# A change to a kernel

A Trainium2 kernel in raw Bass. Each change is traced through the code before it is run; then its result is given, and at the end why.

## The inputs

From the reference program:

~~~python
D_MODEL = 1024
BATCH = 1
SEQ = 256
DEPTH = 1
CHUNK = 64
D_CONV = D_MODEL
CONV_WIDTH = 31
D_SGU = D_MODEL
SGU_BLOCK = 128
SGU_GROUPS = 8
SGU_GROUP_DIM = D_SGU // SGU_GROUPS
D_IN = 2 * D_CONV + 2 * D_SGU + 2 * D_MODEL
SPLITS = (D_CONV, 2 * D_CONV, 2 * D_CONV + 2 * D_SGU, 2 * D_CONV + 2 * D_SGU + D_MODEL)
N_EXPERTS = 32
TOP_K = 4
D_EXPERT = D_MODEL
SWIGLU_LIMIT = 7.0
SWIGLU_ALPHA = 1.702
MOE_BLOCK = 128
LN_EPS = 1e-5
DEEPNORM_ALPHA = float((2 * DEPTH) ** 0.25)
DEEPNORM_BETA = float((8 * DEPTH) ** -0.25)
DEPTH_2 = 2
N_MIXERS = 2
N_POOL_LAYERS = (DEPTH_2 + 1) // 2
N_GDN_LAYERS = DEPTH_2 // 2
PLE_DIM = 256
D_FF = 4 * D_MODEL
POOL_WINDOWS = (2, 4, 8, 16)
N_POOL_GROUPS = len(POOL_WINDOWS)
POOL_GROUP = D_MODEL // N_POOL_GROUPS
GDN_HEADS = 8
GDN_HEAD_DIM = 128
GDN_KEY_DIM = GDN_HEADS * GDN_HEAD_DIM
GDN_VAL_DIM = GDN_HEADS * GDN_HEAD_DIM
GDN_CONV_DIM = 2 * GDN_KEY_DIM + GDN_VAL_DIM
CONV_WIDTH_2 = 4
RMS_EPS = 1e-6
L2_EPS = 1e-6
def setup_inputs(seed=0):
    out = dict(first_inputs(seed))
    for name, value in second_inputs(seed + 1).items():
        if name != "x":
            out[name + "_2"] = value
    return out
def setup_inputs(seed=0):
    import zlib
    import numpy as np
    out = dict(_drawn_inputs(seed))
    spreads = {}
    factors = {'b_mod': 4.473,
     'b_in': 8.0,
     'conv_b': 8.0,
     'ln_a_g': 8.0,
     'ln_a_b': 33.121,
     'b_a': 23.851,
     'ln_v_g': 8.0,
     'ln_v_b': 38.342,
     'b_s': 7.676,
     'b_b': 25.721,
     'b_out': 8.0,
     'b_router': 22.125,
     'b_gu': 8.0,
     'b_dn': 8.0,
     'post2_b': 3.048,
     'pool_b_2': 4.198,
     'gdn_norm_w_2': 25.824,
     'ple_gate_b_2': 8.0}
    for name, (base, spread) in spreads.items():
        noise = np.random.default_rng([zlib.crc32(name.encode()), seed]).standard_normal(out[name].shape)
        drawn = base * np.exp(spread * noise) if base else spread * noise
        out[name] = __import__('jax').numpy.asarray(drawn.astype(out[name].dtype))
    for name, factor in factors.items():
        out[name] = (out[name] * factor).astype(out[name].dtype)
    return out
~~~

## The kernel

This version passes the check below. Parts that the changes do not touch are left out, as marked.

~~~python
from contextlib import ExitStack
import concourse.bass as bass
from concourse import mybir
F32 = mybir.dt.float32
F32R = mybir.dt.float32r
BF16 = mybir.dt.bfloat16
I32 = mybir.dt.int32
ALU = mybir.AluOpType
ACT = mybir.ActivationFunctionType
AX = mybir.AxisListType
P = 128
BANKS = 8
# ... lines 13 to 29 left out
def build(nc, A, out):
    S, D = A["x"].shape[1], A["x"].shape[2]
    NT = S // P
# ... lines 33 to 36 left out
    NE = A["w_router"].shape[2]
# ... lines 38 to 50 left out
    with ctx:
        def sb(name, shape, dt=F32):
            return ctx.enter_context(nc.sbuf_tensor(name, shape, dt))
        def sem(name):
            return ctx.enter_context(nc.semaphore(name))
# ... lines 56 to 69 left out
        before = sb("before", [P, P])
# ... lines 71 to 94 left out
        gateT = sb("gateT", [NE, S])
# ... lines 96 to 102 left out
        banks = [ctx.enter_context(nc.psum_tensor(f"bank{i}", [P, BANK], F32)) for i in range(BANKS)]
# ... lines 104 to 246 left out
        def split_unit(eng, i, part):
            raw = ring[:, i % RING2, :, :]
            if part == "high":
                eng.wait_ge(w_full[i % RING2], landed_count(PRE + i))
                eng.wait_ge(w_used, PRE + NU * NE + max(i - SPLITS + 1, 0))
                nc.scalar.activation(unit_high(i), raw, ACT.Copy).then_inc(w_high, 1)
# ... lines 253 to 264 left out
        def split_early(eng, i, part):
            n = split_unit_of[i]
            raw = slot_area[slot_of(n)].rearrange("p (k n) -> p k n", n=BANK)
            if part == "high":
# ... lines 269 to 275 left out
                nc.scalar.activation(part_high(i), raw, ACT.Copy).then_inc(early_high, 1)
# ... lines 277 to 294 left out
        def group(name, n, align=None):
            while align is not None and total[0] % BANKS != align:
# ... lines 297 to 299 left out
        for name, n in (("cols", 1), ("mod1", 1), ("mod1T", 1), ("hT", 4), ("a_gate", 4), ("a_val", 4), ("wsT", 2),
                        ("mod2", 2), ("v", 4), ("u", 4), ("mod2T", 2), ("g_a", 4), ("g_b", 4), ("mix", 4),
                        ("w_b", 4), ("convT", 4), ("yaT", 4), ("w_a", 4), ("gates_bc", 4), ("w_out", 4), ("h2T", 4),
                        ("router", 1), ("h2_tok", 4), ("pos", 1), ("gateT", 1)):
            group(name, n, align=first_group["convT"] % BANKS if name == "yaT" else None)
# ... lines 305 to 309 left out
        for i in range(2):
# ... lines 311 to 349 left out
            group(f"xT_{i}", 4)
# ... lines 351 to 353 left out
        def G(name, i=0):
            return first_group[name] + i
        def bank(g):
            return banks[g % BANKS]
        used, at = {}, [0] * BANKS
# ... lines 359 to 366 left out
        sizes["gateT"], sizes["convT"] = 1, 4
        for name in names:
            for g in range(first_group[name], first_group[name] + sizes[name]):
                at[g % BANKS] += 1
                used[g] = at[g % BANKS]
        bank_full = [sem(f"bank_full{i}") for i in range(BANKS)]
        bank_free = [sem(f"bank_free{i}") for i in range(BANKS)]
        def claim(pe, g):
            if used[g] > 1:
                pe.wait_ge(bank_free[g % BANKS], used[g] - 1)
        def full(eng, g):
            eng.wait_ge(bank_full[g % BANKS], used[g])
        def emptied(eng, g):
            eng.wait_ge(bank_free[g % BANKS], used[g])
        def fills(ins, g):
            ins.then_inc(bank_full[g % BANKS], 1)
        def empties(ins, g):
            ins.then_inc(bank_free[g % BANKS], 1)
# ... lines 385 to 395 left out
        ws_in = sem("ws_in")
        rows_in = sem("rows_in")
        bc_in = sem("bc_in")
        bc_used = sem("bc_used")
        b_out_in, b_out_used = sem("b_out_in"), sem("b_out_used")
        b_s_in = sem("b_s_in")
        g1_ready = sem("g1_ready")
        late_in = sem("late_in")
        consts = sem("consts")
        pool_step = sem("pool_step")
        dve_step = sem("dve_step")
        act_step = sem("act_step")
        conv_step = sem("conv_step")
        mix_biased = sem("mix_biased")
        cond_ready = sem("cond_ready")
        wsT_ready = sem("wsT_ready")
        mod1_ready = sem("mod1_ready")
        hid_ready = sem("hid_ready")
        mod2_ready = sem("mod2_ready")
        xn_ready = sem("xn_ready")
        conv_ready = sem("conv_ready")
        v_ready = sem("v_ready")
        m_ready, m_high, m_low = sem("m_ready"), sem("m_high"), sem("m_low")
        ya_high, ya_low = sem("ya_high"), sem("ya_low")
        bias_high, bias_rest = sem("bias_high"), sem("bias_rest")
        route_ready = sem("route_ready")
        bgu_ready = sem("bgu_ready")
        order_ready = sem("order_ready")
        areas_free = sem("areas_free")
        moe_pe, moe_dve, moe_act = sem("moe_pe"), sem("moe_dve"), sem("moe_act")
        over_pe, over_dve, over_act = sem("over_pe"), sem("over_dve"), sem("over_act")
        diag_ready = sem("diag_ready")
# ... lines 428 to 433 stand in the diff
        gate_biased = sem("gate_biased")
        ffn_in = sem("ffn_in")
        ple_in = sem("ple_in")
        windows_ready = sem("windows_ready")
        x_ready = sem("x_ready")
        cpad_ready = sem("cpad_ready")
        silu_ready = sem("silu_ready")
        conv4_ready = sem("conv4_ready")
        gdn_dve = sem("gdn_dve")
        gdn_act = sem("gdn_act")
        u_ready = sem("u_ready")
        next_ready, g_row_exp = sem("next_ready"), sem("g_row_exp")
        pe_mark = sem("pe_mark")
        out_done = sem("out_done")
        COL, c0 = {}, 0
        for name, n in (("c", ND), ("b_mod", 48), ("b_in", 48), ("conv_b", ND), ("ln_a_g", ND), ("ln_a_b", ND),
                        ("b_a", ND), ("b_b", ND), ("b_out", ND),
                        ("gdn_conv", 3 * ND * GTAPS), ("conv_w", TAPS * ND)):
            COL[name] = c0
            c0 += n
        assert c0 <= BANK
        packs = area[:, 10 * 2048:10 * 2048 + 5 * P].rearrange("p (k n) -> p k n", n=P)
        PACK_ROWS = (128, 3 * ND, 96, 128, TAPS * ND - 128)
        b_s_bc = area[:, 10 * 2048 + 1024:11 * 2048].rearrange("p (g i) -> p g i", i=P)
        ws_raw, wsT = half(9, 0), half(9, 1)
        mod_row = area[:, 9 * 2048:9 * 2048 + 1024].rearrange("p (r n) -> p r n", n=BANK)
        row8 = area[0:1, 10 * 2048:10 * 2048 + D]
        def col(name, i):
            return cols[:, COL[name] + i:COL[name] + i + 1]
        def rows(v):
            return v.rearrange("(r n) -> r n", n=P)
        window = apad[:, :, :].rearrange("p m t -> p (m t)")[:, 0:len(WINDOWS) * 3 * P]\
            .rearrange("p (g b t) -> p g b t", g=len(WINDOWS), b=3)
        pool_scale_bc, pool_b_bc = a(9)[:, D:2 * D], a(7)[:, D:2 * D]
        pool_w = a(2).rearrange("p (g k d) -> p g k d", g=4, k=2)
# ... lines 469 to 508 left out
        bgu_parts = w7[0:96, 1024:2048].bitcast(BF16)
        bgu_raw = a(3)[0:96, :]
        bgu_split = a(4)[0:96, 1024:2048].bitcast(BF16)
# ... lines 512 to 516 left out
        s_ = {n: sm[:, i, :, :] for i, n in enumerate(
            ("b", "al", "abs", "sp", "gl", "beta", "g", "last", "eg", "kd", "ssq", "ssk", "sso", "ea", "t0"))}
# ... lines 519 to 531 left out
                else:
                    _, blocks = b
                    eng.wait_ge(self.over_sem, blocks * self.over_len + (self.over_base + self.over[step]))
            def started(self, eng, where, less=0):
                g, j, _ = where
                eng.wait_ge(self.sem, g * self.per + (self.base + self.first[j] - less))
            def over_done(self, eng, blocks):
                eng.wait_ge(self.over_sem, blocks * self.over_len + self.over_base)
            def step(self, ins, b):
                ins.then_inc(self.sem if isinstance(b, int) else self.over_sem, 1)
        PE = Steps(moe_pe, over_pe, (PE_MAIN, PE_MAIN), PE_OVER, 3)
        DV = Steps(moe_dve, over_dve, (DVE_FIRST, DVE_MAIN), DVE_OVER, 2)
        AC = Steps(moe_act, over_act, (ACT_FIRST, ACT_SECOND), ACT_OVER, 3, over_base=1)
        def experts(eng, steps, overflow, last_block):
            me = [eng.engine]
            head = {eng.engine: 0} if steps is PE else None
            blocks_done = nc.alloc_registers(f"blocks_{nc.next_id()}", engines=me)
            nc.regs_mov(blocks_done, 0)
            with nc.Fori(0, NE // EG, engines=me, head_slot=head) as g:
                for j in range(EG):
                    n_tok = eng.value_load(counts[0:1, bass.ds(g * EG + j, 1)], min_val=0, max_val=S)
                    turn = f"turn_{nc.next_id()}"
                    at_block = nc.alloc_registers(f"{turn}_b", engines=me)
                    nc.regs_mov(at_block, 1)
                    nc.br(turn, engines=me)
                    with nc.body(turn, valid_engines=me):
                        b = nc.snap(at_block, min_val=1, max_val=NBLK - 1)
                        with eng.If(n_tok - b * BLK > 0):
                            overflow((g, j, (b, nc.snap(blocks_done, min_val=0, max_val=S))))
                            nc.regs_alu(blocks_done, blocks_done, 1, op=ALU.add)
                        with eng.Else():
                            nc.regs_mov(at_block, NBLK)
                        nc.regs_alu(at_block, at_block, 1, op=ALU.add)
# ... lines 565 to 571 stand in the diff
            def load(n):
                s = slot_of(n)
                if n >= PRE + RING2:
                    sp.wait_ge(w_split, n - PRE - RING2 + 1)
                elif n >= PRE:
                    sp.wait_ge(w_used, PRE + NU * (NE - 1) + s + 1)
                else:
                    if slot_freed[n]:
                        kind, count = slot_freed[n]
                        sp.wait_ge(w_used if kind == "used" else early_split, count)
                    if s == RING:
                        sp.wait_ge(areas_free, 1)
                    elif s == RING + 4:
                        sp.wait_ge(w_used, used_at[first_unit["g_b_0"] + 1])
                dst = slot_area[s]
                if len(stream[n][1].shape) == 3:
                    dst = dst.rearrange("p (k n) -> p k n", n=BANK)
                sp.dma_start(dst, stream[n][1]).then_inc(w_full[s], 16)
            drawn = {e: e for e in range(EG)}
            def expert_source(u, at):
                if at not in drawn:
                    if at == EG:
                        sp.wait_ge(order_ready, 1)
                    drawn[at] = sp.value_load(turns_of[0:1, at:at + 1], min_val=0, max_val=NE - 1)
                w = A["w_gu"] if u < NGU else A["w_dn"]
                w = w[0, bass.ds(drawn[at], 1), :, :]
                if u < NGU:
                    return w[:, P * u:P * (u + 1), :].rearrange("o p n -> p (o n)")
                v = DN_ORDER[u - NGU]
                return w[:, 2 * P * v:2 * P * (v + 1), :].rearrange("o (p k) n -> p (o k n)", k=2)
            r = 0
            for v in (A["b_a"][0], A["b_b"][0], A["b_out"][0]):
                sp.dma_start(packs[r:r + ND, 1, :], rows(v)).then_inc(packs_in, 16)
                r += ND
            cw = A["conv_w"][0].rearrange("j (m n) -> (j m) n", n=P)
            for dst, src in ((packs[0:96, 2, :], A["gdn_conv_2"][0].rearrange("j (m n) -> (j m) n", n=P)),
                             (packs[0:P, 3, :], cw[0:P, :]), (packs[0:PACK_ROWS[4], 4, :], cw[P:TAPS * ND, :])):
                sp.dma_start(dst, src).then_inc(packs_in, 16)
            for n in range(PRE):
                load(n)
                if n == first_unit["a_val_0"] + 1:
                    full(sp, G("mod1T"))
                    sp.dma_start(ws_raw, A["w_s"][0].rearrange("g i j -> i g j")).then_inc(ws_in, 16)
                    emptied(sp, G("cols"))
                    sp.dma_start(b_s_bc.rearrange("p g i -> p (g i)"),
                                 A["b_s"][0].rearrange("(o g) i -> o (g i)", o=1).to_broadcast([P, D]))\
                        .then_inc(b_s_in, 16)
                    sp.dma_start(w_router[:, :, :], A["w_router"][0].rearrange("(k p) e -> p k e", p=P))\
                        .then_inc(rows_in, 16)
                    sp.dma_start(router_bc[:, :], A["b_router"][0:1, :].to_broadcast([P, NE])).then_inc(rows_in, 16)
            for n, (e, u) in enumerate(load_order):
                s = expert_slot(e % EG, u)
                if n >= ER:
                    sp.wait_ge(w_used, PRE + use_order(e - (EG if u in TWICE else 1), u) + 1)
                elif s < RING + 2:
                    sp.wait_ge(w_used, held[s][1])
                elif s == RING + 2:
                    sp.wait_ge(w_used, PRE)
                elif s == RING + 3:
                    emptied(sp, G("w_out", 3))
                elif s == RING + 4:
# ... lines 633 to 639 stand in the diff
            sp.dma_start(ple_proj[0], A["ple_proj_2"][0].rearrange("(k p) n -> p k n", p=P)).then_inc(ple_in, 16)
            for n in range(PRE, len(stream)):
                load(n)
            for t in range(NT):
                sp.wait_ge(x_ready, 4 * NT + t + 1)
                sp.dma_start(out[0, t * P:(t + 1) * P, :], x_tok[:, t, :]).then_inc(out_done, 16)
            sp.wait_ge(out_done, 16 * NT)
        @block.gpsimd
        def _(pool):
            n = [0]
            def link(ins):
                n[0] += 1
                ins.then_inc(pool_step, 1)
                pool.wait_ge(pool_step, n[0])
            def masked(t, pattern, base, cm, op, fill):
                link(nc.gpsimd.affine_select(out=t, in_=t, compare_op=op, fill=fill, base=base,
                                             pattern=pattern, channel_multiplier=cm))
            link(nc.gpsimd.memset(ident[:, :], 0.0))
            masked(ident[:, :], [[-1, P]], 0, 1, ALU.not_equal, 1.0)
            link(nc.gpsimd.memset(ones[:, :], 1.0))
            link(nc.gpsimd.memset(minus_half[:, :], -0.5))
            nc.gpsimd.memset(apad[:, :, 0:PADC], 0.0).then_inc(consts, 1)
            roots = [0]
            def inverse_root(t):
                roots[0] += 1
                pool.wait_ge(root_asked, roots[0])
                nc.gpsimd.tensor_tensor(t, t, minus_half[:, 0:t.shape[1]], ALU.pow).then_inc(root_given, 1)
            def norm_root():
                inverse_root(rstd[:, :])
            norm_root()
            link(nc.gpsimd.memset(before[:, :], 1.0))
            masked(before[:, :], [[1, P]], 0, -1, ALU.is_gt, 0.0)
# ... lines 672 to 724 left out
            nc.gpsimd.tensor_tensor(bgu_raw, bgu_raw, bgu_split, ALU.subtract).then_inc(bias_rest, 1)
            third = slice(2 * NE, 3 * NE)
            pool.wait_ge(bias_high, 2)
            nc.gpsimd.tensor_tensor(bgu_raw[third, :], bgu_raw[third, :], bgu_tmp[third, :], ALU.subtract)\
                .then_inc(bias_rest, 1)
            pool.wait_ge(bias_rest, 2)
            for t in (0, 0, 1):
                inverse_root(rstd[:, t:t + 1])
            load_norm(2)
            inverse_root(rstd[:, 1:2])
            pool.wait_ge(conv_ready, 1)
            pool.wait_ge(bgu_ready, 1)
            full(pool, G("gates_bc", 3))
            for gi, w in enumerate(WINDOWS):
                near, far = window[:, gi, 0:2, :], window[:, gi, 2, :]
                link(nc.gpsimd.memset(window[:, gi, :, :], 1.0 / w))
                masked(near, [[0, 2], [1, P]], 0, -1, ALU.is_ge, 0.0)
                masked(near, [[0, 2], [-1, P]], w - 1, 1, ALU.is_ge, 0.0)
                masked(far, [[-1, P]], w - 1 - P, 1, ALU.is_ge, 0.0)
                link(nc.gpsimd.tensor_scalar(window[:, gi, 0, 0:w], window[:, gi, 0, 0:w], float(w), None, ALU.mult))
                link(nc.gpsimd.tensor_tensor(window[:, gi, 0, 0:w], window[:, gi, 0, 0:w], inv_pos[:, 0:w], ALU.mult))
                for b in range(2):
                    link(nc.gpsimd.tensor_tensor(window[:, gi, b, :], window[:, gi, b, :], ident[:, :],
                                                 ALU.subtract))
            nc.gpsimd.sem_inc(windows_ready, 1)
            def tile_root(t):
                inverse_root(rstd[:, t:t + 1])
            def unit_low_here(i):
                pool.wait_ge(w_high, i + 1)
                pool.wait_ge(w_split, i)
                nc.gpsimd.tensor_tensor(unit_low(i), ring[:, i % RING2, :, :], unit_high(i), ALU.subtract)\
                    .then_inc(w_split, 1)
            pool.wait_ge(w_used, PRE + NU * (NE - 1))
            pool.dma_start(pool_scale_bc, A["pool_scale_2"][0:1, :].to_broadcast([P, D])).then_inc(pool_loads, 16)
            pool.wait_ge(moe_pe, PE.base + NE // EG * PE.per - (len(PE_MAIN) - 1 - PE_MAIN.index("next_gathered")))
# ... lines 760 to 773 stand in the diff
            pool.wait_ge(x_scaled, 1)
            nc.gpsimd.tensor_tensor(x_tok[:, 1, :], x_tok[:, 1, :], pool_b_bc, ALU.add).then_inc(alpha_x1, 1)
            tile_root(0)
            tile_root(1)
            load((alog_bc[:, :], A["gdn_a_log_2"][0:1, :].to_broadcast([P, HEADS])),
                 (dt_bc[:, :], A["gdn_dt_bias_2"][0:1, :].to_broadcast([P, HEADS])),
                 (normw_bc[:, :], A["gdn_norm_w_2"][0:1, :].to_broadcast([P, P])),
                 (w_ba[:, :, :], gdn_in[:, 4 * D:4 * D + 2 * HEADS].rearrange("(k p) n -> p k n", p=P)))
            load_norm(4)
            cp = apad[:, :, :].rearrange("p m t -> p (m t)")[:, 0:8 * (S + 3)]\
                .rearrange("p (c m t) -> p c m t", c=2, m=4)
            nc.gpsimd.memset(cp[:, :, :, 0:3], 0.0).then_inc(cpad_ready, 1)
            tile_root(0)
            tile_root(1)
            load_norm(5)
            for nm in ("ssq", "ssk"):
                for n_ in range(NT):
                    inverse_root(s_[nm][:, n_, :])
            inverse_root(s_["sso"][:, 0, :])
            for i in (1, 2):
                unit_low_here(LATE["gdn_out"] + i)
            inverse_root(s_["sso"][:, 1, :])
            tile_root(0)
            tile_root(1)
            load_norm(6)
            tile_root(0)
            tile_root(1)
        @block.tensor
        def _(pe):
            mm = nc.tensor.matmul
            owed = [False]
            def settle(ins):
                if owed[0]:
# ... lines 807 to 1127 left out
            transposed(G("gateT"), [(gate_of[:, t, 0:NE], t * P) for t in range(NT)])
# ... lines 1129 to 1146 left out
            def gate_up_bias():
                for part, bk in ((0, bG), (1, bU)):
                    for hf in range(2):
                        mm(bk[hf * BLK:(hf + 1) * BLK, :], expert_sel[:, :],
                           bgu_parts[:, (2 * part + hf) * BANK:(2 * part + hf + 1) * BANK],
# ... lines 1152 to 1208 left out
            pe.wait_ge(moe_dve, 1)
            for dh in range(2):
                gather_pair(banks[FIRST[dh]], dh)
            emptied(pe, G("gateT"))
            pe.wait_ge(route_ready, 4)
            pe.wait_ge(bgu_ready, 1)
            for i in range(4):
                t, hf = i // NH, i % NH
                ins = mm(banks[i][:, :], gateT[:, t * P:(t + 1) * P], b_dn_sb[:, hf * BANK:(hf + 1) * BANK],
                         start=True, stop=False)
            step(ins)
            def overflow(w):
                DV.did(pe, w, "slots1")
                gather(w, slots_o)
                gate_up_bias()
                DV.did(pe, w, "tokens")
                gate_and_up(w, lambda kt: xg_o[:, kt, :], False)
                DV.did(pe, w, "spread1")
                scatter(b=w[2])
                spread_transposed(w, spread)
                activation_T(w, 0, bG)
                activation_T(w, 1, bU)
                down(w, False)
            def last_block(w, done):
                j = w[1]
                DV.started(pe, w)
                gate_up_bias()
                if j == 0:
                    AC.did(pe, (w[0], EG - 1, 0), "staged_in", pairs_ago=1)
                gate_and_up(w, lambda kt: xg[kt // UK][:, kt % UK, j * BLK:(j + 1) * BLK], True)
                DV.did(pe, w, "spread1")
                scatter().then_inc(w_used, 1)
                if j == 0:
                    DV.did(pe, w, "next_slots3")
                gather_pair(bX, j)
                activation_T(w, 0, bG)
                activation_T(w, 1, bU)
# ... lines 1246 to 1252 stand in the diff
            for t in range(NT):
                for hf in range(2):
                    scatter_part(t, hf, y_high)
            pe.wait_ge(moe_dve, DV.base + NE // EG * DV.per + 1)
            for t in range(NT):
                for hf in range(2):
                    fills(scatter_part(t, hf, y_low, stop=True), G("moe", 2 * t + hf))
            def p_product(i):
                pe.wait_ge(ple_in, 32 * (i + 1))
                transposed(G(f"pT_{i}"), [(p_tok[i][:, t, m * P:(m + 1) * P], m * S + t * P)
                                          for m in range(2) for t in range(NT)])
                emptied(pe, G(f"pT_{i}"))
                pT = p_T[i].rearrange("p (m t) -> p m t", m=2)
                for s in range(NH):
                    for t in range(NT):
                        g = G(f"proj_{i}", NT * s + t)
                        claim(pe, g)
                        for k in range(2):
                            ins = mm(bank(g)[:, :], pT[:, k, t * P:(t + 1) * P],
                                     ple_proj[i][:, k, s * BANK:(s + 1) * BANK], start=k == 0, stop=k == 1)
                        fills(ins, g)
            p_product(0)
            pe.wait_ge(windows_ready, 1)
            for t in range(NT):
                pe.wait_ge(x_ready, t + 1)
                for gi in range(4):
                    g = G("pooled", gi)
                    if t == 0:
                        claim(pe, g)
                    for m in range(2):
                        o = bank(g)[:, m * S + t * P:m * S + (t + 1) * P]
                        fs = slice((2 * gi + m) * P, (2 * gi + m + 1) * P)
# ... lines 1285 to 1289 left out
            pe.wait_ge(scaled, 2)
            pw = pool_w
# ... lines 1292 to 1332 left out
            def ffn(i):
                gname = f"xT_{i}"
# ... lines 1335 to 1577 left out
        def _(act):
# ... lines 1579 to 1599 left out
            empties(f(mod_row[:, 0, :], bank(g)[:, :], ACT.Copy), g)
# ... lines 1601 to 1615 left out
            for q in range(4):
                emptied(act, G("hT", q))
                f(feat_r(1)[:, 2 * q:2 * q + 2, :], feat(8)[:, 2 * q:2 * q + 2, :], ACT.Copy).then_inc(h_high, 1)
# ... lines 1619 to 1632 left out
            def modulation_row(r):
# ... lines 1634 to 1636 left out
                empties(f(mod_row[:, r, :], bank(g)[:, :], ACT.Copy), g)
# ... lines 1638 to 1659 left out
            for hf in range(NH):
                for t in range(NT):
                    g = G("convT", NT * hf + t)
                    full(act, g)
                    empties(f(tok(8)[:, t, hf * BANK:(hf + 1) * BANK], bank(g)[:, :], ACT.Copy), g)
            for q in range(4):
# ... lines 1666 to 1669 left out
                f(feat_r(8)[:, 2 * q:2 * q + 2, :], feat(2)[:, 2 * q:2 * q + 2, :], ACT.Copy).then_inc(ya_high, 1)
            early.below(22)
            act.wait_ge(late_in, 64)
            f(bgu_split, bgu_raw, ACT.Copy).then_inc(bias_high, 1)
# ... lines 1674 to 1678 left out
            def m_part(q):
                act.wait_ge(m_ready, q + 1)
                f(feat_r(7)[:, 2 * q:2 * q + 2, :], feat(6)[:, 2 * q:2 * q + 2, :], ACT.Copy).then_inc(m_high, 1)
# ... lines 1682 to 1687 left out
            for q in range(2):
                g = G("gates_bc", q)
                full(act, g)
                empties(f(g1_bc[:, q * BANK:(q + 1) * BANK], bank(g)[:, :], ACT.Copy), g)
            act.wait_ge(bias_rest, 1)
            f(bgu_split[NE:2 * NE, :], bgu_raw[NE:2 * NE, :], ACT.Copy)
            f(bgu_tmp[2 * NE:3 * NE, :], bgu_raw[2 * NE:3 * NE, :], ACT.Copy).then_inc(bias_high, 1)
            act.wait_ge(bias_rest, 2)
            f(bgu_split[2 * NE:3 * NE, :], bgu_raw[2 * NE:3 * NE, :], ACT.Copy).then_inc(bias_high, 1)
# ... lines 1697 to 1702 left out
                    mi = 4 * hf + m
                    ins = f(feat(1)[:, mi, t * P:(t + 1) * P], bank(g)[:, m * P:(m + 1) * P], ACT.Identity,
                            bias=modc[:, 24 + mi:25 + mi], scale=sc2p[:, mi:mi + 1])
                empties(ins, g)
            def tokens_copied(t):
                for hf in range(NH):
                    g = G("h2_tok", NH * t + hf)
                    full(act, g)
                    empties(f(h2_tok[:, t, hf * BANK:(hf + 1) * BANK], bank(g)[:, :], ACT.Copy), g)
            for hf in range(NH):
                scaled_features(0, hf)
            tokens_copied(0)
            act.wait_ge(b_out_used, 1)
            for q in range(2):
                g = G("gates_bc", 2 + q)
                full(act, g)
                empties(f(g2_bc[:, q * BANK:(q + 1) * BANK], bank(g)[:, :], ACT.Copy), g)
            scaled_features(1, 0)
            f(cond[:, 0, 0:1], minus_half[:, 0:1], ACT.Exp)
            act.wait_ge(route_ready, 1)
            for t in range(NT):
                ins = f(R["ex"][:, t, :], R["tmp"][:, t, :], ACT.Exp)
            ins.then_inc(moe_act, 1)
            tokens_copied(1)
            def act_block(w):
                DV.did(act, w, "gate_min")
                AC.step(f(g_sig, g_min, ACT.Sigmoid, scale=SWIGLU), w[2])
                if isinstance(w[2], int) and w[1] == EG - 1:
                    AC.step(f(xg[0], xg_staged, ACT.Copy), w[2])
                DV.did(act, w, "weight")
                if isinstance(w[2], int):
                    act.wait_ge(w_used, w[0] * (EG * NU) + (PRE + (w[1] + 1) * NU))
# ... lines 1735 to 1744 stand in the diff
                load(gate_b_bc, A["ple_gate_b_2"][i:i + 1, :].to_broadcast([P, D]), ffn_in)
            def p_columns(i):
                g = G(f"pT_{i}")
                full(act, g)
                empties(f(p_T[i], bank(g)[:, :], ACT.Copy), g)
            def p_products(i):
                for s in range(NH):
                    for t in range(NT):
                        g = G(f"proj_{i}", NT * s + t)
                        full(act, g)
                        empties(f(ple[:, t, s * BANK:(s + 1) * BANK], bank(g)[:, :], ACT.Copy), g)
            late = Splitter(act, "high")
            p_columns(0)
            late.below(2)
            p_products(0)
            late.below(3)
            for q in range(4):
                g = G("pooled", q)
                full(act, g)
                empties(f(feat(8)[:, 2 * q:2 * q + 2, :], bank(g)[:, :].rearrange("p (m t) -> p m t", m=2),
                          ACT.Copy), g)
            f(x_tok[:, 1, :], x_tok[:, 1, :], ACT.Copy, scale=ALPHA2).then_inc(x_scaled, 1)
            full(act, G("pool_tok", 3))
            act.wait_ge(alpha_x, 1)
            act.wait_ge(alpha_x1, 1)
            load_gate_b(0)
            def copy_high(gname, t):
                for hf in range(NH):
                    g = G(gname, NH * t + hf)
                    full(act, g)
                    f(feat_r(X_HIGH)[:, 4 * hf:4 * hf + 4, t * P:(t + 1) * P],
# ... lines 1776 to 1784 stand in the diff
                        g = G(f"gate_{i}", NT * s + t)
                        act.wait_ge(gate_biased, NT * NH * i + NT * s + t + 1)
                        empties(f(tok(6)[:, t, s * BANK:(s + 1) * BANK], bank(g)[:, :], ACT.Sigmoid), g)
                w0 = LATE[f"w1_{i}"]
                def square_high(q):
                    c = HID_HIGH[q // 4] * 2048 + q % 4 * BANK
                    emptied(act, G(f"w1_{i}", q))
                    f(area_r[:, c:c + BANK], area[:, HID * 2048 + q * BANK:HID * 2048 + (q + 1) * BANK],
                      ACT.Square).then_inc(hid_high, 1)
                NQ = 2 * DFF // BANK
                for q in range(NQ):
                    if q % 2 == 0:
                        late.below(w0 + q + 4)
                    g = G(f"w1_{i}", q)
                    full(act, g)
                    empties(f(area[:, HID * 2048 + q * BANK:HID * 2048 + (q + 1) * BANK], bank(g)[:, :],
                              ACT.Relu), g)
                    if q < NQ - 4:
                        square_high(q)
                late.below(w0 + NQ + 2)
                for q in range(NQ - 4, NQ):
                    square_high(q)
                late.below(w0 + 2 * NQ + 2)
            ffn(0)
            copy_high("x4T", 0)
            late.below(LATE["qkv"] + 1)
            copy_high("x4T", 1)
            cp = apad[:, :, :].rearrange("p m t -> p (m t)")[:, 0:8 * (S + 3)]\
                .rearrange("p (c m t) -> p c m t", c=2, m=4)
            sl = [half(6, j).rearrange("p (m u) d -> p m (u d)", m=4) for j in range(2)]
            act.wait_ge(cpad_ready, 1)
            def silu(s):
# ... lines 1817 to 1838 left out
            for s in range(6):
# ... lines 1840 to 1842 left out
                for q in range(2):
                    g = G(f"qkv{s}", q)
                    full(act, g)
                    f(cp[:, s % 2, 2 * q:2 * q + 2, 3:3 + S],
                      bank(g)[:, :].rearrange("p (m t) -> p m t", m=2), ACT.Copy)
                    for m in range(2):
                        ins = f(sl[s % 2][:, 2 * q + m, :], bank(g)[:, m * S:(m + 1) * S], ACT.Copy,
# ... lines 1850 to 1866 left out
            f(s_["sp"], s_["abs"], ACT.Ln, bias=1.0).then_inc(gdn_act, 1)
# ... lines 1868 to 1871 left out
            def copy_heads(name, dst):
                for q in range(2):
                    g = G(name, q)
                    full(act, g)
                    empties(f(dst[:, 4 * q:4 * q + 4, :],
                              bank(g)[:, :].rearrange("p (h d) -> p h d", d=P), ACT.Copy), g)
# ... lines 1878 to 1887 left out
            def chunk_copies(n_):
                copy_heads(f"u.{n_}", u_tok)
                for q in range(2):
# ... lines 1891 to 1895 left out
                    empties(f(w_T[:, 4 * q:4 * q + 4, :, :],
                              bank(g)[:, :].rearrange("p (h c d) -> p h c d", c=2, d=KCH), ACT.Copy), g)
                for c in range(2):
                    r = slice(c * KCH, (c + 1) * KCH)
                    first = 2 * n_ + c == 0
                    for q in range(2):
# ... lines 1902 to 1905 left out
                        empties(f(o_tok[r, 4 * q:4 * q + 4, :],
                                  bank(g)[r if first else QS, :].rearrange("p (h d) -> p h d", d=P), ACT.Copy), g)
            def o_high(n_):
                for q in range(2):
                    g = G(f"oT.{n_}", q)
                    full(act, g)
                    f(tok_r(4)[:, n_, q * BANK:(q + 1) * BANK], bank(g)[:, :], ACT.Copy).then_inc(x_high, 1)
# ... lines 1913 to 1956 left out
        def _(dve):
# ... lines 1958 to 1964 left out
            def inverse_root():
                roots[0] += 1
                dve.sem_inc(root_asked, 1)
# ... lines 1968 to 1970 left out
            def moments():
# ... lines 1972 to 1976 left out
                dve.sem_inc(root_asked, 1)
# ... lines 1978 to 2008 left out
            def tick(s, k=1):
                dve.sem_inc(s, k)
            def tile_norm(t, ready):
# ... lines 2012 to 2015 left out
                dve.sem_inc(root_asked, 1)
# ... lines 2017 to 2227 left out
            def tile_norms(t):
# ... lines 2229 to 2233 left out
                dve.sem_inc(root_asked, 1)
# ... lines 2235 to 2282 left out
            dve.wait_ge(moe_act, 1)
# ... lines 2284 to 2339 left out
                return dve.value_load(turns_of[0:1, bass.ds(turn, 1)], min_val=0, max_val=last)
            def expert_row(e):
                step(v.tensor_copy(expert_sel[:, :], expert_hot[:, bass.ds(e, 1)].to_broadcast([96, BLK])))
            def limited(w):
                PE.did(dve, w, "gate_up")
                step(v.tensor_scalar(g_min, banks[5][:, :], LIMIT, None, ALU.min), w[2])
                step(v.tensor_scalar(u_clip, banks[6][:, :], LIMIT, -LIMIT, ALU.min, ALU.max), w[2])
            def gated(w):
                AC.did(dve, w, "sigmoid")
                step(v.tensor_tensor(g_act, g_min, g_sig, ALU.mult), w[2])
                DV.did(dve, w, "gated")
                for i in range(2):
                    cs = slice(i * 256, (i + 1) * 256)
                    step(v.scalar_tensor_tensor(e_act[:, cs], u_clip[:, cs], 1.0, g_act[:, cs], ALU.add, ALU.mult), w[2])
            def copy_act_T(w):
                for i, bk in enumerate((banks[5], banks[6])):
                    PE.did(dve, w, f"act_T{i}")
                    step(v.tensor_copy(actT[:, 2 * i:2 * i + 2, :],
                                       bk[:, 0:256].rearrange("p (j s) -> p j s", s=P)), w[2])
            for e in range(EG):
                for t in range(NT):
                    n[0] += 1
                    v.tensor_scalar(slots[:, t, e * BLK:(e + 1) * BLK], slot_row[:, 0, 0, :],
                                    place[:, t, e:e + 1], None, ALU.is_equal).then_inc(dve_step, 1)
            dve.wait_ge(dve_step, n[0])
            tick(moe_dve)
            g = G("gateT")
            full(dve, g)
            empties(v.tensor_copy(gateT[:, :], bank(g)[0:NE, 0:S]), g)
            emptied(dve, g)
            tick(route_ready)
            sort_experts()
            dve.wait_ge(moe_pe, 1)
# ... lines 2373 to 2379 stand in the diff
                AC.over_done(dve, done)
                step(v.scalar_tensor_tensor(y_low, banks[7][:, :], weight[:, 0:1], y_high, ALU.mult, ALU.subtract), w[2])
            def weights_T(w):
                PE.did(dve, w, "spread_T")
                step(v.tensor_scalar(hot_T, banks[4][:, 0:S], 0.0, None, ALU.is_gt), w[2])
                step(v.tensor_reduce(weight[:, 0:1], banks[4][:, 0:S], AX.X, ALU.add), w[2])
            def overflow(w):
                b = w[2]
                e = expert_at(w[0] * EG + w[1])
                PE.started(dve, w)
                find_slots(slots_o, e, b)
                rest_of_y(w, b[1])
                find_spread(spread, e, b)
                PE.did(dve, w, "gathered")
                copy_tokens(xg_o, b)
                limited(w)
                gated(w)
                copy_act_T(w)
                weights_T(w)
            def last_block(w, done):
                at, j = w[0] * EG, w[1]
                here, following = expert_at(at + j), expert_at(at + (j + 1), NE)
                ahead = [expert_at(at + (EG + i), NE) for i in range(EG)] if j == 0 else ()
                PE.started(dve, w)
                for i, e in enumerate(ahead):
                    find_slots(slots[:, :, i * BLK:(i + 1) * BLK], e, 0)
                rest_of_y(w, done)
                find_spread(spread, here, 0)
                limited(w)
                gated(w)
                PE.did(dve, w, "next_gathered")
                copy_tokens(xg_staged if j == 0 else xg[1])
                expert_row(following)
                copy_act_T(w)
                weights_T(w)
            experts(dve, DV, overflow, last_block)
            dve.wait_ge(moe_act, AC.base + NE // EG * AC.per)
            step(v.scalar_tensor_tensor(y_low, banks[7][:, :], weight[:, 0:1], y_high, ALU.mult, ALU.subtract))
            ytmp = tok(4)
            for t in range(NT):
                for hf in range(NH):
                    g = G("moe", 2 * t + hf)
                    full(dve, g)
                    cs = slice(hf * BANK, (hf + 1) * BANK)
                    empties(v.tensor_tensor(ytmp[:, t, cs], bank(g)[:, :], g2_bc[:, cs], ALU.mult), g)
                for hf in range(NH):
                    cs = slice(hf * BANK, (hf + 1) * BANK)
                    emptied(dve, G("moe", 2 * t + hf))
                    n[0] += 1
                    v.scalar_tensor_tensor(x_tok[:, t, cs], x_tok[:, t, cs], ALPHA1, ytmp[:, t, cs],
                                           ALU.mult, ALU.add).then_inc(dve_step, 1)
                for hf in range(NH):
# ... lines 2432 to 2437 stand in the diff
            dve.wait_ge(scaled, 3)
            v.scalar_tensor_tensor(x_tok[:, 0, :], x_tok[:, 0, :], ALPHA2, pool_b_bc, ALU.mult, ALU.add)\
                .then_inc(alpha_x, 1)
            dve.wait_ge(alpha_x, 1)
            residual("pool_tok", 0, 1.0)
            def ffn(i):
                w0 = LATE[f"gate{i}"]
                tile_norm(0, x_ready)
                if i == 0:
                    residual("pool_tok", 1, 1.0)
                    x_low("xT_0", 0)
                    late.below(w0 + 2)
                    tile_norm(1, x_ready)
                else:
                    residual_half("gdn_out", 1, 1, ALPHA2)
                    tile_norm(1, x_ready)
                    late.below(w0 + 2)
                    x_low("xT_1", 0)
                x_low(f"xT_{i}", 1)
                late.below(w0 + 3)
                dve.wait_ge(ffn_in, 16 * (i + 1))
                for s in range(NH):
                    late.below(w0 + 2 * s + 4)
                    for t in range(NT):
                        g = G(f"gate_{i}", NT * s + t)
                        full(dve, g)
                        v.tensor_tensor(bank(g)[:, :], bank(g)[:, :], gate_b_bc[:, s * BANK:(s + 1) * BANK], ALU.add)\
                            .then_inc(gate_biased, 1)
                pe_part = tok(6)
                for s in range(NH):
                    for t in range(NT):
                        emptied(dve, G(f"gate_{i}", NT * s + t))
# ... lines 2470 to 2508 left out
            def sums_there(ss, count):
                dve.wait_ge(summed, count)
                link(v.tensor_scalar(s_[ss], s_[ss], 1e-6, None, ALU.add))
                dve.sem_inc(root_asked, NT)
# ... lines 2513 to 2561 left out
            link(v.scalar_tensor_tensor(s_["sp"], s_["al"], 0.0, s_["sp"], ALU.max, ALU.add))
            link(v.scalar_tensor_tensor(s_["gl"], s_["sp"], -1.0,
# ... lines 2564 to 2686 left out
            def o_sums(n_):
# ... lines 2688 to 2690 left out
                dve.sem_inc(root_asked, 1)
# ... lines 2692 to 2831 left out
~~~

## The check

Each version is built for the chip and then run in the instruction-level simulator with its race detector on. The run must end, and the outputs must be finite and agree with the reference within bounds. A version can fail by a data race, a semaphore race, a deadlock, NaN or inf, wrong values, a read of memory that it has not written, or a refusal by the build. The simulator fills memory that was never written with NaN and refuses most reads of bytes that still belong to an earlier tile. The race detector takes semaphore waits and drains, with what follows from them, as order. Queue order serves between TensorE's matmuls and transposes, except in the row-tile case below; on another engine it does not order a compute instruction's write after an earlier compute instruction's read, whatever the distance. It also counts as data races, when nothing orders them, two engines on one PSUM bank and 32-partition quadrant, reads included; two matmuls from different row tiles of one tiling mode into one bank and quadrant; and two Pool instructions in which different Q7 cores both read or both write the same 16 partitions, the cores being counted from each operand's start partition. A wait on an engine's compute instruction covers its earlier compute instructions. Most reads of SBUF or PSUM bytes last written under another tensor's name are refused, padding included.

## Change 1, to the kernel above

~~~diff
--- before.py
+++ after.py
@@ -428,6 +428,7 @@
         scaled = sem("scaled")
         pool_loads = sem("pool_loads")
         alpha_x = sem("alpha_x")
+        parts_cast = sem("parts_cast")
         summed = sem("summed")
         x_scaled = sem("x_scaled")
         alpha_x1 = sem("alpha_x1")
@@ -565,7 +566,7 @@
                         nc.br_lt(at_block, NBLK, on_true=turn, on_false=f"{turn}_end", engines=me)
                     nc.switch_bb(f"{turn}_end")
                     last_block((g, j, 0), nc.snap(blocks_done, min_val=0, max_val=S))
-        FIRST = [b for b in range(BANKS // 2, BANKS) if b != G("gateT") % BANKS][:2]
+        FIRST = [b for b in range(BANKS // 2, BANKS) if b != G("gateT") % BANKS][:2][::-1]
         block = ctx.enter_context(nc.Block())
         @block.sync
         def _(sp):
@@ -633,7 +634,7 @@
                     full(sp, G("h2_tok", 3))
                 elif s == RING + 5:
                     sp.wait_ge(moe_pe, 3)
-                    sp.wait_ge(moe_act, 2)
+                    sp.wait_ge(parts_cast, 1)
                 sp.dma_start(slot_area[s], expert_source(u, e)).then_inc(w_full[s], 16)
             sp.wait_ge(w_used, PRE + NU * (NE - 1))
             sp.dma_start(p_tok[0], A["p_2"][0, 0].rearrange("(t p) c -> p t c", p=P)).then_inc(ple_in, 16)
@@ -760,14 +761,7 @@
             for dst, src in ((pool_w, A["pool_w_2"][0].rearrange("g (k p) d -> p g k d", p=P)),
                              (pool_b_bc, A["pool_b_2"][0].rearrange("(o g) d -> o (g d)", o=1).to_broadcast([P, D]))):
                 pool.dma_start(dst, src).then_inc(pool_loads, 16)
-            def scaled_weights(k):
-                nc.gpsimd.tensor_tensor(pool_w[:, :, k, :], pool_w[:, :, k, :],
-                                        pool_scale_bc.rearrange("p (g d) -> p g d", g=4), ALU.mult).then_inc(scaled, 1)
-            pool.wait_ge(pool_loads, 48)
-            scaled_weights(0)
             tile_root(0)
-            scaled_weights(1)
-            nc.gpsimd.tensor_tensor(pool_b_bc, pool_b_bc, pool_scale_bc, ALU.mult).then_inc(scaled, 1)
             tile_root(1)
             load_norm(3)
             pool.wait_ge(scaled, 3)
@@ -1246,7 +1240,8 @@
                 DV.did(pe, w, "next_tokens")
                 spread_transposed(w, spread)
                 down(w, True)
-            pe.wait_ge(moe_act, 3)
+            pe.wait_ge(parts_cast, 1)
+            pe.wait_ge(moe_dve, 2)
             experts(pe, PE, overflow, last_block)
             pe.wait_ge(moe_act, AC.base + NE // EG * AC.per)
             pe.wait_ge(moe_dve, DV.base + NE // EG * DV.per)
@@ -1735,10 +1730,12 @@
                 else:
                     PE.did(act, w, "down")
                 AC.step(f(y_high, banks[7][:, :], ACT.Identity, scale=weight[:, 0:1]), w[2])
-            f(bgu_parts, bgu_split, ACT.Copy).then_inc(moe_act, 1)
+            f(bgu_parts, bgu_split, ACT.Copy).then_inc(parts_cast, 1)
             act.wait_ge(moe_pe, 2)
             f(xg[1], banks[FIRST[1]][:, :].rearrange("p (d s) -> p d s", s=2 * BLK), ACT.Copy).then_inc(moe_act, 1)
             f(weight[:, 0:1], minus_half[:, 0:1], ACT.Copy, scale=0.0).then_inc(over_act, 1)
+            act.wait_ge(moe_act, 2)
+            act.sem_inc(moe_act, 1)
             act.wait_ge(route_ready, 4)
             experts(act, AC, act_block, lambda w, done: act_block(w))
             def load_gate_b(i):
@@ -1776,9 +1773,9 @@
                       bank(g)[:, :].rearrange("p (m c) -> p m c", c=P), ACT.Copy).then_inc(x_high, 1)
             def ffn(i):
                 w0 = LATE[f"gate{i}"]
+                copy_high(f"xT_{i}", 0)
                 late.below(w0 + 3)
-                for t in range(NT):
-                    copy_high(f"xT_{i}", t)
+                copy_high(f"xT_{i}", 1)
                 for s in range(NH):
                     late.below(w0 + 2 * s + 4)
                     for t in range(NT):
@@ -2373,7 +2370,7 @@
             link(v.tensor_copy(xg[0], banks[FIRST[0]][:, :].rearrange("p (d s) -> p d s", s=2 * BLK)))
             link(v.tensor_copy(expert_sel[:, :], expert_hot[:, 0:1].to_broadcast([96, BLK])))
             tick(moe_dve)
-            dve.wait_ge(moe_act, 3)
+            dve.wait_ge(moe_act, 2)
             link(v.memset(banks[7][:, :], 0.0))
             def rest_of_y(w, done):
                 AC.started(dve, w)
@@ -2432,6 +2429,11 @@
                     dve.wait_ge(dve_step, n[0])
                     piece_stats(x_tok, t, hf)
                 tile_norm(t, x_ready)
+            dve.wait_ge(pool_loads, 48)
+            for k in range(2):
+                v.tensor_tensor(pool_w[:, :, k, :], pool_w[:, :, k, :], pool_scale_bc.rearrange("p (g d) -> p g d", g=4),
+                                ALU.mult).then_inc(scaled, 1)
+            v.tensor_tensor(pool_b_bc, pool_b_bc, pool_scale_bc, ALU.mult).then_inc(scaled, 1)
             late.below(1)
             for q in range(4):
                 full(dve, G("pooled", q))
~~~

### Trace

1. Hunks in order.
   - New semaphore `parts_cast`.
   - `FIRST` is reversed. It names the banks of the two first gathers.
   - SP's guard for slot `RING + 5` goes from `moe_act` 2 to `parts_cast` 1.
   - Pool loses the three scaling products and the `pool_loads` 48 wait.
   - PE waits `parts_cast` 1 and `moe_dve` 2 before `experts`, where it waited `moe_act` 3.
   - ACT's cast increments `parts_cast`. After the `weight` copy it waits `moe_act` 2, then does `sem_inc(moe_act, 1)`.
   - ACT's `ffn` copies tile 0 before `late.below(w0 + 3)`.
   - DVE waits `moe_act` 2 instead of 3 before the `banks[7]` memset.
   - DVE gains the three scaling products on `pool_w` and `pool_b_bc`, after its `pool_loads` 48 wait.

2. Which banks are in `FIRST`? Group starts: cols 0, mod1 1, mod1T 2, hT 3, a_gate 7, a_val 11, wsT 15, mod2 17, v 19, u 23, mod2T 27, g_a 29, g_b 33, mix 37, w_b 41, convT 45. `yaT` is aligned to 5 and starts at 53. Then w_a 57, gates_bc 61, w_out 65, h2T 69, router 73, h2_tok 74, pos 78, gateT 79. 79 % 8 = 7, assuming the omitted body of `group` only pads and advances. The list was [4, 5] and is now [5, 4]. `gather_pair(banks[FIRST[dh]], dh)`, the DVE copy to `xg[0]` and the ACT copy to `xg[1]` all index it, so the data halves stay matched.

3. Can a gather now meet an old reader? h2_tok groups 76 and 77 sit in banks 4 and 5. The dh=0 gather now writes bank 5 instead of 4. The printed loop has no wait between gathers, and `gather_pair` is generic. The waits for `h2_tok` must therefore be before the loop, in part in omitted lines. Both gathers stay behind the same point, so the swap moves neither ahead of it.

4. `moe_act` values. Exp gives 1, the `xg[1]` copy gives 2, and `act.sem_inc` gives 3 after `act.wait_ge(moe_act, 2)`. `AC` has base 3, so later counts are unchanged. All increments come from ACT. The explicit wait orders the sequencer's increment after the copy's, so a wait at 2 or 3 cannot be met by differing increments.

5. PE no longer waits for ACT's read of `banks[FIRST[1]]`, now bank 4. What does PE write first? In `last_block(g=0, j=0)`, `DV.started` is at base 2, already reached. `gate_up_bias()` writes bG and bU. DVE's `limited` reads these as banks 5 and 6. DVE's read of bank 5 is linked before its second `tick(moe_dve)`, and PE waits `moe_dve` 2. ACT may still be reading bank 4, which is a different bank. Without the reversal this would collide; with it, it does not.

6. Does PE read `xg[1]` too early? `gate_and_up` follows `AC.did(pe, (w[0], EG - 1, 0), "staged_in", pairs_ago=1)`. ACT steps are sigmoid, y_high in the first block and sigmoid, staged_in, y_high in the second, five per pair. For g=0 the target is 3 + 2 + 2 - 5 = 2. That is exactly the `xg[1]` copy. At g=1 it is 7, as before. So the `xg[1]` read, and later writes of bank 4 (`gather_pair(bX, j)`, the spread transpose), come after the copy.

7. An overflow block on the first expert? PE starts with `DV.did(pe, w, "slots1")`. DVE reaches that step only after `dve.wait_ge(moe_act, 2)`, so ACT's copy is complete before any overflow gather. `expert_sel` is written before `moe_dve` 2 and `bgu_parts` before `parts_cast` 1; both are waited for ahead of `experts`.

8. Is `weight` ready at `moe_act` 3? The `sem_inc` does not show that the `weight` copy completed. `rest_of_y` does `AC.started(dve, w)` and then `AC.over_done(dve, done)`, which at 0 blocks waits `over_act` 1. That increment is on the copy itself. DVE's memset of bank 7 follows the emptying of gateT by DVE, and no ACT access of bank 7 precedes `experts`. SP's overwrite at `RING + 5` waits on the cast that formerly made `moe_act` 2, so its meaning is kept.

9. Scaling on DVE. `pool_loads` receives 16 for `pool_scale_bc` and 32 for `pool_w` and `pool_b_bc`, 48 in all. Can `load_norm(3)` now fill that count early? `load_norm(2)` ran before these DMAs. Had it used this semaphore, the passing wait of 48 would not have covered three DMAs, so it evidently uses another; its body is left out. Views are [128, 4, 256] for both operands, fp32 in SBUF from partition 0, legal for `tensor_tensor`.

10. Consumers of `scaled`. PE waits 2: both k slices of `pool_w`. DVE waits 3 before reading `pool_b_bc`, so its own read-after-write has the semaphore. The Trainium skill's VectorE page says the DRAIN alone does not make that safe, and `dve.wait_ge(scaled, 3)` supplies the wait. Pool waits 3 before its add on `pool_b_bc`. The three products write disjoint bytes and share only reads of the scale.

11. A cycle through Pool? DVE needs the DMAs, which Pool issues before `tile_root(0)`. DVE has by then passed both `tile_norm` calls, which needed those roots. Pool's wait for `scaled` 3 follows both roots. DVE then reaches the products without needing anything further from Pool. This chain ends.

12. ACT `ffn` reorder. For i=0, ACT already did `late.below(3)`. DVE's `late.below(1)` and `late.below(w0 + 2)` suggest gate0 starts at 0, so nothing changes there. In any case DVE's `tile_norm(0)` precedes `late.below(w0 + 2)`, so PE can fill xT_0 tile 0 without further ACT splits.

13. For i=1, `copy_high("xT_1", 0)` needs `tile_norm(0)`, which needs all gdn_out units. Were their high parts made before `ffn(1)` on ACT? Those ACT lines are left out. DVE's own `late.below(w0 + 2)` for i=1 comes after both norms, so the norms do not need that call. A cycle arises if ACT left a gdn_out unit to its old `late.below(w0 + 3)`. `unit_low_here` for gdn_out + 1 and + 2 stands in Pool before the last `sso` root, which suggests those highs are made inside the earlier phase. Unit + 3 cannot be shown from the printed code. `copy_high` does not wait on `x_low`, so DVE's later placement of that read does not bind ACT.

14. Weighing. Ranked risks are a hang on xT_1 from unseen split positions, then a race on bank 4 or `xg[1]`. The riskiest new access is PE's first `gate_and_up` read of `xg[1]`, closed by the `staged_in` wait whose g=0 value is 2. The bank reuse closes through the reversed `FIRST`. The forecast is that this version passes.

Verdict before the run: it passes the check (chance of passing: 80 in 100).

### Result

The version passed the check.

## Why change 1 passed

A near version failed with a semaphore race:

~~~text
SemaphoreRace: DVE (I-12043) waits for semaphore $185 moe_act >= 2, which can be met by Activation (I-10199) (incremented it to 2) and also by Activation (I-10201) (incremented it to 3): on hardware the wait may pass after either.
~~~

From that version to this one:

~~~diff
--- before.py
+++ after.py
@@ -1735,4 +1735,5 @@
             f(xg[1], banks[FIRST[1]][:, :].rearrange("p (d s) -> p d s", s=2 * BLK), ACT.Copy).then_inc(moe_act, 1)
             f(weight[:, 0:1], minus_half[:, 0:1], ACT.Copy, scale=0.0).then_inc(over_act, 1)
+            act.wait_ge(moe_act, 2)
             act.sem_inc(moe_act, 1)
             act.wait_ge(route_ready, 4)
~~~

The weak place is `moe_act`. The cast `f(bgu_parts, bgu_split, ACT.Copy)` now counts on `parts_cast`, so a bare `act.sem_inc(moe_act, 1)` makes up the lost count and keeps later counts at base 3. Exp gives 1 and the `xg[1]` copy gives 2. The bare increment belongs to no copy, so it must not stand in for the copy's.

`act.wait_ge(moe_act, 2)` before it prevents that. The near version lacks only this line. Its message says DVE's wait for `moe_act >= 2` can be met by I-10199 (to 2) and by I-10201 (to 3). From the code these are likely the `xg[1]` copy and the `sem_inc`. The PSUM skill page explains why: a sequencer instruction waits only for dispatch of earlier engine instructions.

PE's `staged_in` wait before `gate_and_up` also comes to 2 at g=0 (3 + 2 + 2 - 5), so it rests on the same line. The reversed `FIRST` = [5, 4] keeps ACT's read in bank 4 while PE's first `gate_up_bias()` writes banks 5 and 6. `moe_dve` 2 covers DVE's read of bank 5.

On a chip. No chip run of this version is shown, and a pass in the simulator leaves that open.

The trace in hindsight. The forecast was right. Step 4 decided it: the wait at 2 makes the extra increment follow the `xg[1]` copy, which is what the near version's message tests. Steps 5 and 6 close bank 5 and the `xg[1]` read; the recount gives gateT 79 in bank 7, `FIRST` [5, 4], and a target of 2. Step 8 is false as written where it says that no ACT access of bank 7 precedes `experts`: ACT copies gates_bc group 63, in bank 7, into `g2_bc` before that. This does no harm, since gateT comes later in that bank and DVE's memset follows the emptying of gateT. Steps 9, 12 and 13 leaned on left-out lines or inference: the semaphore of `load_norm`, the start of gate0, and the last gdn_out unit on ACT. Steps 2 and 3 also assumed the bodies of `group` and the waits before the gathers. The pass settles for the simulator that no deadlock or race arises there.

To carry over. When a bare `sem_inc` replaces a count that an engine instruction used to give, check, for each wait that does not count it, that it is ordered after the increments which that wait counts or after the wait itself, and recompute every wait that targets those lower values, including ones built from a base and an offset.
